# A change to a kernel

A Trainium2 kernel in raw Bass. Each change is traced through the code before it is run; then its result is given, and at the end why.

## The inputs

From the reference program:

~~~python
D_MODEL = 1024
BATCH = 1
SEQ = 256
DEPTH = 2
N_A_LAYERS = DEPTH // 2
N_B_LAYERS = DEPTH - N_A_LAYERS
N_DENSE = (DEPTH + 1) // 2
N_MOE = DEPTH // 2
SSM_WIDTH = D_MODEL
SSM_GROUP = 16
SSM_GROUPS = SSM_WIDTH // SSM_GROUP
SSM_STATE = 64
SSM_CHUNK = 128
DT_MIN = 1e-3
DT_MAX = 1e-1
N_HEADS = 8
QK_NOPE_DIM = 128
QK_ROPE_DIM = 64
V_HEAD_DIM = 128
QK_HEAD_DIM = QK_NOPE_DIM + QK_ROPE_DIM
Q_LORA_RANK = 384
KV_LORA_RANK = 256
ROPE_THETA = 10000.0
Q_BLOCK = 128
SOFTMAX_SCALE = QK_HEAD_DIM ** -0.5
D_FF = 2816
N_EXPERTS = 8
TOP_K = 2
EXPERT_FF = 3584
MOE_BLOCK = 128
NORM_EPS = 1e-6
kernel_name = 'hybrid_s5_mla_moe_yoco'
~~~

The reference program's inputs, by name, type and shape:

~~~text
x: float32 [1, 256, 1024]
c: float32 [1, 1024]
positions: int32 [1, 256]
ada_w: float32 [2, 1024, 6144]
ada_b: float32 [2, 6144]
norm_mix_pre: float32 [2, 1024]
norm_mix_post: float32 [2, 1024]
norm_ffn_pre: float32 [2, 1024]
norm_ffn_post: float32 [2, 1024]
ssm_w_in: float32 [1, 1024, 1024]
ssm_log_step: float32 [1, 64]
ssm_a_re: float32 [1, 64, 64]
ssm_a_im: float32 [1, 64, 64]
ssm_b_re: float32 [1, 64, 64, 16]
ssm_b_im: float32 [1, 64, 64, 16]
ssm_c_re: float32 [1, 64, 16, 64]
ssm_c_im: float32 [1, 64, 16, 64]
ssm_d: float32 [1, 1024]
ssm_w_out: float32 [1, 1024, 2048]
kv_ada_w: float32 [1024, 2048]
kv_ada_b: float32 [2048]
kv_norm: float32 [1024]
mla_w_dkv: float32 [1024, 320]
mla_kv_norm: float32 [256]
mla_w_ukv: float32 [256, 2048]
mla_w_dq: float32 [1, 1024, 384]
mla_q_norm: float32 [1, 384]
mla_w_uq: float32 [1, 384, 1536]
mla_w_o: float32 [1, 1024, 1024]
ffn_w_gu: float32 [1, 1024, 5632]
ffn_w_down: float32 [1, 2816, 1024]
moe_router: float32 [1, 1024, 8]
moe_w_gu: float32 [1, 8, 1024, 7168]
moe_w_down: float32 [1, 8, 3584, 1024]
~~~

## The kernel

This version passes the check below. Parts that the changes do not touch are left out, as marked.

~~~python
import concourse.bass as bass
from concourse import mybir
from contextlib import ExitStack
import numpy as np
FP32 = mybir.dt.float32
FP32R = mybir.dt.float32r
I32 = mybir.dt.int32
U32 = mybir.dt.uint32
ALU = mybir.AluOpType
ACT = mybir.ActivationFunctionType
AX = mybir.AxisListType
P = 128
D = 1024
T = 256
TB = T // P
KD = D // P
BANK = 512
# ... lines 18 to 22 left out
PAIRS_KT = PAIRS // KD
CHUNK = 128
WORK = 14000
HEADS, NOPE, ROPE, VD = 8, 128, 64, 128
# ... lines 27 to 32 stand in the diff
E_GROUPS = EFF // FG
SLOTS_E = P
ITEMS = EXPERTS + 3
E_TILES = E_GROUPS + E_GROUPS // 2
QUARTER = WCOLS // 4
Q_OUT = 0
Q_FFN = 4 * 4
Q_EXP = Q_FFN + 4 * 16 + 2
E_QUARTERS = 4 * E_TILES
SPLIT0 = WORK - 8 * QUARTER
C_ID, C_MASK, C_TRI, C_ONES, C_IOTA, C_FREQ = 0, 128, 256, 384, 512, 640
C_STEP = 672
C_N = 800
V_MIXPRE, V_MIXPOST, V_FFNPRE, V_FFNPOST = 0, 16, 32, 48
V_KVNORM, V_KVLORA, V_QNORM, V_SSMD, V_ADAB, V_C = 64, 72, 74, 77, 85, 197
# ... lines 48 to 79 left out
    tiles = [("ada", i, WCOLS) for i in range(4)]
# ... lines 81 to 90 left out
    tiles += [("wo", i, WCOLS) for i in range(2)]
    return tiles
def build(nc, a, out):
    ctx = ExitStack()
    sems = {}
    def S(name):
        if name not in sems:
            sems[name] = ctx.enter_context(nc.semaphore(name))
        return sems[name]
    at_byte = {}
    def sb(name, cols, dt=FP32, rows=P):
        at_byte[name] = -(-nc.sbuf_base // 32) * 32
        return ctx.enter_context(nc.sbuf_tensor(name, [rows, cols], dt))
    TILES = tile_list()
    N0 = len(TILES)
    AT = {(w, i): n for n, (w, i, _) in enumerate(TILES)}
    SUMMED = [AT["ada", t] for t in DVE_ADA]
    def tile_done(n):
        if n in SUMMED:
            return S("ada_summed"), SUMMED.index(n) + 1
        return S("tile_used"), n + 1 - sum(m < n for m in SUMMED)
    with ctx:
        ring = sb("ring", SLOTS * WCOLS)
        cons = sb("cons", C_N)
# ... lines 115 to 130 left out
        idx8 = sb("idx8", TB * 8, U32)
        reg_i = sb("reg_i", 16, I32)
# ... lines 133 to 139 left out
        psum = ctx.enter_context(nc.psum_tensor("psum", [P, 8 * BANK], FP32))
        ident = cons[:, C_ID:C_ID + P]
        ones = cons[:, C_ONES:C_ONES + P]
        iota = cons[:, C_IOTA:C_IOTA + P]
        def bank(b, o=0, n=BANK, p0=0, p1=P):
            return psum[p0:p1, b * BANK + o:b * BANK + o + n]
# ... lines 146 to 148 left out
            def take(self, n):
                self.at += n
                assert self.at <= WORK, self.at
                return work[:, self.at - n:self.at]
# ... lines 153 to 155 left out
        def cols(ap, o, n=1):
            return ap[:, o:o + n]
# ... lines 158 to 171 left out
        sums = [cols(g_im, 0, BANK), cols(g_im, BANK, BANK), tabs[1][0], tabs[1][1], cols(g_im, 0, BANK)]
# ... lines 173 to 186 left out
        krT = m.take(T)
        cqT = m.take(3 * T)
        kT = m.take(HEADS * T)
        vv = m.take(TB * HEADS * VD)
# ... lines 191 to 198 stand in the diff
        m = Area()
        e_sg = m.take(2 * FG)
        e_h = m.take(2 * FG)
        e_hi, e_lo = (rounded(f"e_{n}", "work", m.skip(4 * P), 4 * P) for n in ("hi", "lo"))
        xe_hi, xe_lo = (rounded(f"xe_{n}", "work", m.skip(KD * P), KD * P) for n in ("hi", "lo"))
        pm = m.take(TB * P)
        pT = rounded("pT_e", "work", m.skip(T), T)
# ... lines 206 to 208 left out
        acc = hT
        lg = m.take(TB * 8)
        mx = m.take(TB * 8)
        ixf = m.take(TB * 8)
# ... lines 213 to 219 stand in the diff
        eid = m.take(8)
        silu_tab = m.take(1)
        assert m.at <= SPLIT0
        block = ctx.enter_context(nc.Block())
# ... lines 224 to 227 left out
        NORMS = {"mix0": 0, "mix0p": 4, "ffn0": 8, "ffn0p": 12, "mix1": 16, "kvl": 20, "ql": 24,
                 "mix1p": 28, "ffn1": 32, "ffn1p": 36}
        SQUARED = {"mix0": 1, "ffn0": 2, "ffn0p": 4, "mix1": 5, "kvl": 6, "ql": 7, "mix1p": 9, "ffn1": 10, "ffn1p": 11}
        NORMED = {"mix0": 1, "ffn0": 2, "mix1": 3, "kvl": 5, "ql": 7, "ffn1": 8}
        TURNED = ["mix0", "ffn0", "mix1", "ffn1"]
        MODULATED = ["mix0", "ffn0", "mix1", "kv", "ffn1"]
        RESIDUALS = ["mix0p", "ffn0p", "mix1p", "ffn1p"]
        ACT_SLICES, DVE_SLICES = (0, 1, 4, 5), (2, 3, 6, 7)
        @block.sync
        def _(sp):
            sp.dma_start(vec[:, :], a["vec"]).then_inc(S("vec_loaded"), 16)
            sp.dma_start(cons[:, :], a["cons"]).then_inc(S("cons_loaded"), 16)
            sp.dma_start(x[:, :].rearrange("p (b d) -> p b d", b=TB),
                         a["x"].rearrange("(b p) d -> p b d", p=P)).then_inc(S("x_loaded"), 16)
            for n, (w, i, c) in enumerate(TILES):
                if n >= SLOTS:
                    sp.wait_ge(*tile_done(n - SLOTS))
# ... lines 245 to 249 left out
            def expert_tiles(j, e):
                for t in range(E_TILES):
                    kind, g = tile_order(E_GROUPS)[t]
                    n = N0 + t
                    sp.wait_ge(S("tile_used"), tile_done(n - SLOTS)[1] + E_TILES * j)
                    src = a["e_gu"][e, g, :, :] if kind == "gu" else a["e_dn"][e, g, :, :]
                    sp.dma_start(tile(n), src).then_inc(S(f"tile_loaded{n % SLOTS}"), 16)
            with sp.Fori(0, EXPERTS) as j:
                expert_tiles(j, j)
            sp.wait_ge(S("items_ready"), 1)
            n_items = sp.value_load(reg_i[0:1, 0:1], min_val=EXPERTS, max_val=ITEMS)
# ... lines 261 to 271 left out
        def _(act):
# ... lines 273 to 276 left out
            def squares(tag, src, junk, wait, n, src1=None):
# ... lines 278 to 280 left out
                act.activation(junk, src, ACT.Square, accum_out=cols(stat, k)).then_inc(S("squares"), 1)
# ... lines 282 to 285 left out
            def normed(tag):
                k = NORMS[tag] + 2
                act.wait_ge(S("rstd"), k // 4 + 1)
                act.activation(cols(xn, D, D), cols(x, D, D), ACT.Copy, scale=cols(stat, k + 1)
                               ).then_inc(S("normed_act"), 1)
            def modulate(turned, scale, shift, dst):
                for k in ACT_SLICES:
                    act.wait_ge(S("turned"), 4 * TURNED.index(turned) + k // 2 + 1)
                    act.activation(cols(dst, k * T, T), bank(k // 2, (k % 2) * T, T), ACT.Identity,
                                   scale=cols(mcol, scale + k), bias=cols(adaC, shift + k)
                                   ).then_inc(S("mod_act"), 1)
            def ada_row(i, t):
                act.wait_ge(*tile_done(AT["ada", t]))
                if i >= 1:
                    act.wait_ge(S("ada_turned"), i)
                act.activation(rowbuf[0:1, :], bank(6 + i % 2, 0, BANK, 0, 1), ACT.Copy).then_inc(S("ada_row"), 1)
# ... lines 302 to 308 left out
            act.activation(q[5], q[3], ACT.Sin, scale=0.5).then_inc(S("theta_sin"), 1)
# ... lines 310 to 314 left out
            act.activation(cols(rope, 64, 64), rp[0], ACT.Sin, scale=TWO_PI).then_inc(S("rope_tab"), 1)
            act.activation(cols(rope, 0, 64), rp[1], ACT.Sin, scale=TWO_PI).then_inc(S("rope_tab"), 1)
            def tables(k):
# ... lines 318 to 324 left out
                act.activation(sin, ph_a, ACT.Sin, scale=TWO_PI).then_inc(S("table"), 1)
                act.activation(ph_b, ph_a, ACT.Abs).then_inc(S("phase_abs"), 1)
                act.wait_ge(S("phase_abs"), k + 1)
                act.activation(cos, ph_b, ACT.Sin, scale=-TWO_PI, bias=half_pi).then_inc(S("table"), 1)
            tables(0)
            act.wait_ge(S("blocks_loaded"), 16)
            act.activation(c_im, c_im, ACT.Copy, scale=-1.0).then_inc(S("c_negated"), 1)
            act.wait_ge(*tile_done(AT["w_in", 1]))
            for k in ACT_SLICES:
                act.activation(cols(hT, k * T, T), bank(k // 2, (k % 2) * T, T), ACT.Copy).then_inc(S("u_act"), 1)
            act.wait_ge(S("bb_turned"), 4)
            act.activation(bbT[1], psum[:, 6 * BANK:8 * BANK], ACT.Copy).then_inc(S("bbT_im"), 1)
            act.activation(cn_re, c_re, ACT.Copy, scale=-1.0).then_inc(S("c_negated"), 1)
# ... lines 338 to 354 left out
            def split(q0, n, o, quarters, j=0, first=0):
                for i in range(first, quarters):
                    qn = q0 + i
                    if i == first:
                        act.wait_ge(S(f"tile_loaded{n % SLOTS}"), 16 * (n // SLOTS + 1) + j * 16 * (E_TILES // SLOTS))
                    if qn >= 4:
                        act.wait_ge(S("quarter_used"), qn - 3 + j * E_QUARTERS)
                    act.activation(w_hi[qn % 4][:, :], tile(n, i * QUARTER, QUARTER), ACT.Copy
                                   ).then_inc(S("w_hi"), 1)
            split(Q_OUT, AT["w_out", 0], 0, 4)
            for i in range(4):
                if i < 3:
                    split(Q_OUT + 4 * (i + 1), AT["w_out", i + 1], 0, 4)
# ... lines 368 to 373 left out
                for b in range(TB if i >= 1 else 0):
# ... lines 375 to 377 left out
                    act.activation(cols(f_h, b * FG, FG), cols(zz, b * D + (i - 1) * FG, FG), ACT.Square,
                                   accum_out=cols(z_squares, 4 * b + i - 1)).then_inc(S("z_squares"), 1)
            act.activation(cols(tab_junk, 10), cols(ones, 0), ACT.Sqrt)
            root("mix0p")
            split(Q_FFN, AT["ffn_gu", 0], 0, 4)
            squares("ffn0", cols(x, 0, D), cols(hsT, 0, D), "residual_pool", 1)
            normed("ffn0")
            act.wait_ge(S("gates"), 2)
# ... lines 386 to 393 stand in the diff
                wide = blocks_ * P
                def used(kind, g):
                    return q0 + quarters_before(groups, kind, g) + (4 if kind == "gu" else 2) + j * E_QUARTERS
                def part(kind, g, i0=0, i1=4):
                    q1 = q0 + quarters_before(groups, kind, g)
                    if kind == "gu":
                        split(q1, n0 + place(groups, kind, g), 0, i1, j, i0)
                    else:
                        h = 2 * (g % 2)
                        split(q1 - h, n0 + place(groups, kind, g // 2), 0, h + 2, j, h)
                def silu(g):
                    act.wait_ge(S("quarter_used"), used("gu", g))
                    for b in range(blocks_):
                        if blocks_ == 2:
                            if g >= 1:
                                act.wait_ge(S(tag + "_h"), 2 * g - 1 + b)
                            src, dst = bank(2 * (g % 2) + b, 0, FG), cols(sg, b * FG, FG)
                        else:
                            if g >= 2:
                                act.wait_ge(S(tag + "_h"), g - 1 + j * groups)
                            src, dst = bank(g % 2, 0, FG), cols(sg, (g % 2) * FG, FG)
                        act.activation(dst, src, ACT.Silu).then_inc(S(tag + "_silu"), 1)
                def turned(g):
# ... lines 417 to 419 left out
                    act.activation(h_hi[:, (g % 2) * 2 * wide:(g % 2 + 1) * 2 * wide],
                                   bank(TURN_BANK[blocks_][g % 2], 0, 2 * wide),
                                   ACT.Copy).then_inc(S(tag + "_hi"), 1)
# ... lines 423 to 431 left out
                for g in range(groups):
# ... lines 433 to 442 left out
                    if g + 2 == groups and blocks_ == 1:
                        item_tokens(j + 1)
            swiglu("f", TB, F_GROUPS, f_hi, f_sg, AT["ffn_gu", 0], Q_FFN, 0)
# ... lines 446 to 448 left out
            normed("mix1")
# ... lines 450 to 453 left out
            for k in range(2):
                act.wait_ge(S("ckv_turned"), 1)
                act.activation(cols(ckvT, k * T, T), bank(2, k * T, T), ACT.Copy, scale=cols(vec, V_KVLORA + k)
                               ).then_inc(S("ckvT"), 1)
            squares("ql", cols(cq, 0, QLORA), cols(xn, 0, QLORA), "cq", 1)
            for k in range(3):
                act.wait_ge(S("cq_turned"), 1)
                act.activation(cols(cqT, k * T, T), psum[:, 3 * BANK + k * T:3 * BANK + (k + 1) * T], ACT.Copy,
                               scale=cols(vec, V_QNORM + k)).then_inc(S("cqT"), 1)
            for i in range(8):
                act.wait_ge(S("kq"), i + 1)
                dst = kT if i < 4 else qT
# ... lines 466 to 489 stand in the diff
                    act.activation(cols(xeT, k * P, P), psum[:, 6 * BANK + k * P:6 * BANK + (k + 1) * P],
                                   ACT.Identity, scale=cols(mcol, 32 + k), bias=cols(adaC, 48 + A_SHF + k)
                                   ).then_inc(S("xe_act"), 1)
                act.wait_ge(S("xe_act"), 4 * j + 4)
                act.activation(xe_hi[:, 0:BANK], cols(xeT, 0, BANK), ACT.Copy).then_inc(S("xe_hi"), 1)
                act.wait_ge(S("xe_dve"), 4 * j + 4)
                act.activation(xe_hi[:, BANK:D], cols(xeT, BANK, BANK), ACT.Copy).then_inc(S("xe_hi"), 1)
            def gated_result(j):
                act.wait_ge(S("quarter_used"), Q_EXP + E_QUARTERS * j)
                act.wait_ge(S("gate_s"), j + 1)
# ... lines 500 to 505 stand in the diff
                    swiglu("e", 1, E_GROUPS, e_hi, e_sg, N0, Q_EXP, j)
                with act.Else():
                    act.nop()
            gated_result(n_items)
            squares("ffn1p", cols(acc, 0, D), cols(hsT, 0, D), "experts_done", 1)
        @block.gpsimd
        def _(pool):
            def phases(k):
                if k >= 1:
                    pool.wait_ge(S("table"), 2 * k)
                step_ = cols(cons, C_STEP, CHUNK).unsqueeze(1).broadcast_to([P, PAIRS_KT, CHUNK])
                pool.tensor_tensor(ph_a.rearrange("p (q t) -> p q t", t=CHUNK),
                                   turns[:, PAIRS_KT * k:PAIRS_KT * (k + 1)].unsqueeze(2)
                                   .broadcast_to([P, PAIRS_KT, CHUNK]), step_, ALU.mult
                                   ).then_inc(S("phase_step"), 1)
                pool.wait_ge(S("phase_step"), 2 * k + 1)
                pool.tensor_scalar(ph_b, ph_a, MAGIC, MAGIC, ALU.add, ALU.subtract).then_inc(S("phase_step"), 1)
                pool.wait_ge(S("phase_step"), 2 * k + 2)
                pool.tensor_tensor(ph_a, ph_a, ph_b, ALU.subtract).then_inc(S("phase"), 1)
# ... lines 525 to 539 left out
            for i in range(3):
                pool.wait_ge(S("scaled"), i + 1)
                src = (zz, hsT, hsT)[i]
                pool.tensor_tensor(cols(x, 0, D), cols(x, 0, D), cols(src, 0, D), ALU.add
                                   ).then_inc(S("residual_pool"), 1)
            pool.wait_ge(S("items_ready"), 1)
            n_items = pool.value_load(reg_i[0:1, 0:1], min_val=EXPERTS, max_val=ITEMS)
            def item_tokens(j):
                for c in range(2):
                    pool.wait_ge(S("xe_hi"), 2 * j + c + 1)
                    pool.tensor_tensor(xe_lo[:, c * BANK:(c + 1) * BANK], cols(xeT, c * BANK, BANK),
                                       xe_hi[:, c * BANK:(c + 1) * BANK], ALU.subtract).then_inc(S("xe_lo"), 1)
# ... lines 552 to 558 left out
        def _(dve):
            chained = [0]
            def link(ins):
                chained[0] += 1
                ins.then_inc(S("dve_chain"), 1)
                dve.wait_ge(S("dve_chain"), chained[0])
            def mean_root(tag, width, src=None, junk=None, meanwhile=lambda: None):
                k = NORMS[tag]
                if src is not None:
                    link(dve.scalar_tensor_tensor(junk, src, 1.0, src, ALU.mult, ALU.mult,
                                                  accum_out=cols(stat, k + 1)))
# ... lines 570 to 575 left out
                dve.reciprocal(cols(stat, k + 2, 2), cols(stat, k, 2)).then_inc(S("rstd"), 1)
                dve.wait_ge(S("rstd"), k // 4 + 1)
            def normed(tag):
                mean_root(tag, D, cols(x, D, D), cols(xn, D, D))
                dve.tensor_scalar(cols(xn, 0, D), cols(x, 0, D), cols(stat, NORMS[tag] + 2), None, ALU.mult
                                  ).then_inc(S("normed"), 1)
            def latent_normed(tag, src, width, step):
                mean_root(tag, width, cols(src, step, width), cols(xn, 512, width))
                for b in range(TB):
                    dve.tensor_scalar(cols(src, b * step, width), cols(src, b * step, width),
                                      cols(stat, NORMS[tag] + 2 + b), None, ALU.mult).then_inc(S("normed"), 1)
            def modulate(turned, scale, shift, dst):
                for k in DVE_SLICES:
                    dve.wait_ge(S("turned"), 4 * TURNED.index(turned) + k // 2 + 1)
                    dve.tensor_scalar(cols(dst, k * T, T), bank(k // 2, (k % 2) * T, T), cols(mcol, scale + k),
                                      cols(adaC, shift + k), ALU.mult, ALU.add).then_inc(S("mod_dve"), 1)
# ... lines 592 to 634 left out
            dve.memset(half_pi, float(np.pi / 2)).then_inc(S("half_pi"), 1)
# ... lines 636 to 702 left out
            dve.wait_ge(*tile_done(AT["w_in", 1]))
# ... lines 704 to 713 left out
            def slice_sum(t):
                dve.wait_ge(S("sum_turned"), DVE_ADA.index(t))
# ... lines 716 to 767 left out
            def split(q0, n, quarters, j=0, first=0, last=True):
                for i in range(first, quarters):
                    qn = q0 + i
                    dve.wait_ge(S("w_hi"), qn + 1 + j * E_QUARTERS)
                    ins = dve.tensor_tensor(w_lo[qn % 4][:, :], tile(n, i * QUARTER, QUARTER), w_hi[qn % 4][:, :],
                                            ALU.subtract)
                    ins.then_inc(S("w_lo"), 1)
                if last:
                    dve.wait_ge(S("w_lo"), q0 + quarters + j * E_QUARTERS)
                    dve.nop().then_inc(S("tile_used"), 1)
            for k in range(KD):
# ... lines 779 to 781 left out
                dve.tensor_tensor(s_lo[:, k * T:(k + 1) * T], cols(hT, k * T, T), s_hi[:, k * T:(k + 1) * T],
                                  ALU.subtract).then_inc(S("s_lo"), 1)
            split(Q_OUT, AT["w_out", 0], 4)
            ada_cols(4, ADA_TILES, ADA_TILES - len(DVE_ADA), len(DVE_ADA))
            for dst, scale, gain in ((8, A_SCF, V_FFNPRE), (16, 48 + A_SCM, V_MIXPRE + 8), (24, A_KV + 8, V_KVNORM),
                                     (32, 48 + A_SCF, V_FFNPRE + 8)):
                gains(dst, scale, gain).then_inc(S("mcols"), 1)
# ... lines 789 to 793 left out
            for i in range(4):
                if i < 3:
                    split(Q_OUT + 4 * (i + 1), AT["w_out", i + 1], 4)
# ... lines 797 to 801 left out
            for b in range(TB):
                last = cols(zz, b * D + 3 * FG, FG)
                link(dve.scalar_tensor_tensor(cols(f_h, 2 * FG + b * FG, FG), last, 1.0, last, ALU.mult, ALU.mult,
                                              accum_out=cols(z_squares, 4 * b + 3)))
            dve.wait_ge(S("z_squares"), 3 * TB)
            link(dve.reduce_sum(cols(stat, NORMS["mix0p"], TB), z_squares[:, :].rearrange("p (b i) -> p b i", b=TB), AX.X))
# ... lines 808 to 821 stand in the diff
                    q1 = q0 + quarters_before(groups, kind, g)
                    if kind == "gu":
                        split(q1, n0 + place(groups, kind, g), i1, j, i0, i1 == 4)
                    else:
                        h = 2 * (g % 2)
                        split(q1 - h, n0 + place(groups, kind, g // 2), h + 2, j, h, g % 2 == 1 or g == groups - 1)
# ... lines 828 to 835 left out
                def turned(g):
                    dve.wait_ge(S(tag + "_hi"), g + 1 + j * groups)
                    o = (g % 2) * 2 * wide_
                    dve.tensor_tensor(h_lo[:, o:o + 2 * wide_], bank(TURN_BANK[blocks_][g % 2], 0, 2 * wide_),
                                      h_hi[:, o:o + 2 * wide_], ALU.subtract).then_inc(S(tag + "_lo"), 1)
# ... lines 841 to 877 left out
            def turn(dst1, dst2, x1, x2, b, lead, t1, t2):
                c_, s_ = cols(rope, b * HALF, HALF), cols(rope, 64 + b * HALF, HALF)
                if lead:
                    c_, s_ = (v_.unsqueeze(1).broadcast_to([P, lead, HALF]) for v_ in (c_, s_))
# ... lines 882 to 898 left out
            dve.tensor_copy(krT, bank(3, 0, T)).then_inc(S("krT"), 1)
            latent_normed("ql", cq, QLORA, QLORA)
            for i in range(TB * 2):
                dve.wait_ge(S("v_kv"), i + 1)
                dve.tensor_copy(cols(vv, i * BANK, BANK), bank(4 + i)).then_inc(S("vv"), 1)
            heads = lambda ap, o: ap.rearrange("p (h d) -> p h d", h=HEADS)[:, :, o:o + HALF]
            rt = [cols(xn, i * 256, 256).rearrange("p (h d) -> p h d", h=HEADS) for i in range(2)]
            for b in range(TB):
                dve.wait_ge(S("qr_"), b + 1)
                dst = cols(qr, b * 512, 512)
                turn(heads(dst, 0), heads(dst, HALF), heads(bank(4 + b), 0), heads(bank(4 + b), HALF), b, HEADS,
                     rt[0], rt[1])
                dve.nop().then_inc(S("qr"), 1)
# ... lines 912 to 1001 stand in the diff
                    dve.tensor_scalar(cols(xeT, k * P, P), psum[:, 6 * BANK + k * P:6 * BANK + (k + 1) * P],
                                      cols(mcol, 32 + k), cols(adaC, 48 + A_SHF + k), ALU.mult, ALU.add
                                      ).then_inc(S("xe_dve"), 1)
            def item_places(j):
                for b in range(TB):
                    col = b * (ITEMS + 1) + j
                    col = slice(col, col + 1) if isinstance(j, int) else bass.ds(col, 1)
# ... lines 1009 to 1014 stand in the diff
                dve.tensor_copy(gate_s, bank(3, 0, 1)).then_inc(S("gate_s"), 1)
            def gated_result(j):
                dve.wait_ge(S("quarter_used"), Q_EXP + E_QUARTERS * j)
# ... lines 1018 to 1021 left out
                dve.scalar_tensor_tensor(ye_lo[:, BANK:D], bank(5), gate_s, ye_hi[:, BANK:D], ALU.mult,
                                         ALU.subtract).then_inc(S("ye_lo"), 1)
                dve.wait_ge(S("ye_hi"), j + 1)
                dve.scalar_tensor_tensor(ye_lo[:, 0:BANK], bank(4), gate_s, ye_hi[:, 0:BANK], ALU.mult,
                                         ALU.subtract).then_inc(S("ye_lo"), 1)
            def add_result(j):
                for i in range(4):
                    dve.wait_ge(S("combined"), 4 * j + i + 1)
# ... lines 1030 to 1039 stand in the diff
                    dve.memset(tmp8, 0.0)
                with dve.Else():
                    dve.nop()
            gated_result(n_items)
            add_result(n_items)
            dve.nop().then_inc(S("experts_done"), 1)
            mean_root("ffn1p", D, cols(acc, D, D), cols(hsT, D, D))
            dve.wait_ge(S("gates"), 4)
            for b in range(TB):
                k = NORMS["ffn1p"] + 2
                link(dve.scalar_tensor_tensor(cols(acc, b * D, D), cols(acc, b * D, D), cols(stat, k + b),
                                              psum[:, 0:2 * BANK], ALU.mult, ALU.mult))
                dve.tensor_tensor(cols(x, b * D, D), cols(x, b * D, D), cols(acc, b * D, D), ALU.add
                                  ).then_inc(S("result"), 1)
        @block.tensor
        def _(pe):
            def turned(tag, src):
                for k in range(KD):
                    for b in range(TB):
                        if k == 0:
                            pe.wait_ge(*((S("normed"), NORMED[tag]) if b == 0 else
# ... lines 1061 to 1087 left out
            def modulated(tag):
                pe.wait_ge(S("mod_act"), 4 * MODULATED.index(tag) + 4)
                pe.wait_ge(S("mod_dve"), 4 * MODULATED.index(tag) + 4)
            def gates(i, b0):
                for k in range(KD):
                    mm = pe.matmul(bank(b0 + k // 4, (k % 4) * P, P), cols(gcol, i * KD + k).broadcast_to([P, P]),
                                   ident, start=True, stop=True)
# ... lines 1095 to 1241 left out
            for tag, name, done, width in (("kv", "dkv", "ckr", KVLORA + ROPE), ("mix1", "dq", "cq_", QLORA)):
                src = hsT if tag == "kv" else hT
# ... lines 1244 to 1254 left out
            for _ in range(2):
                pe.nop().then_inc(S("tile_used"), 1)
            W3 = KVLORA + 2 * ROPE
            pe.wait_ge(S("normed"), NORMED["kvl"])
# ... lines 1259 to 1263 left out
            pe.wait_ge(S("normed"), NORMED["ql"])
            pe.wait_ge(S("krT"), 1)
# ... lines 1266 to 1270 left out
            for i in range(8):
# ... lines 1272 to 1274 left out
                src = ckvT if key else cqT
# ... lines 1276 to 1278 left out
                if i == 4:
# ... lines 1280 to 1288 left out
                    pe.wait_ge(S("vv"), 4)
                    pe.nop().then_inc(S("tile_used"), 1)
# ... lines 1291 to 1293 left out
                for h in range(2):
                    for k in range(kk):
                        mm = pe.matmul(bank(i % 2, h * T, T), tile(n, k * width + (2 * (i % 4) + h) * P, P),
                                       cols(src, k * T, T), start=(k == 0), stop=(k == kk - 1))
                mm.then_inc(S("kq"), 1)
            pe.wait_ge(S("kq_out"), 8)
            pe.nop().then_inc(S("tile_used"), 1)
            n = AT["uqr", 0]
# ... lines 1302 to 1308 left out
            pe.nop().then_inc(S("tile_used"), 1)
            for b in range(TB):
                for k in range(4):
                    mm = pe.transpose(bank(6 + b, k * P, P), cols(qr, b * 512 + k * P, P), ident)
# ... lines 1313 to 1349 stand in the diff
            tile_wait(pe, n + 1)
            for b in range(TB):
                for c in range(2):
                    for k in range(KD):
                        mm = pe.matmul(bank(4 + 2 * b + c), cols(oT, k * T + b * P, P),
# ... lines 1355 to 1361 left out
            for b in range(TB):
# ... lines 1363 to 1365 left out
                mm.then_inc(S("logits"), 1)
            pe.wait_ge(S("chosen"), 1)
            tri = cols(cons, C_TRI, P)
            m0, m1 = cols(msel, 0, 8), cols(msel, 8, 8)
            for dst, parts in ((0, ((tri, m0),)), (8, ((tri, m1), (ones, m0))), (16, ((ones, m0), (ones, m1)))):
# ... lines 1371 to 1378 stand in the diff
                    for b in range(TB):
                        mm = pe.matmul(psum[:, 6 * BANK + k * P:6 * BANK + (k + 1) * P],
                                       cols(xn, b * D + k * P, P), cols(pm, b * P, P),
                                       start=(b == 0), stop=(b == TB - 1))
                    if k % 4 == 3:
                        mm.then_inc(S("dispatched"), 1)
            def turn_places(j):
                for b in range(TB):
                    pe.transpose(bank(2, b * P, P), cols(pm, b * P, P), ident)
# ... lines 1388 to 1391 left out
            def combine(j):
                pe.wait_ge(S("ye_lo"), 2 * (j + 1))
                pe.wait_ge(S("pT_e"), j + 1)
                for i in range(4):
                    b, c = divmod(i, 2)
                    for part in (ye_hi, ye_lo):
                        mm = pe.matmul(bank(COMB[i]), pT[:, b * P:(b + 1) * P], part[:, c * BANK:(c + 1) * BANK],
# ... lines 1399 to 1404 stand in the diff
                    swiglu("e", 1, E_GROUPS, xe_hi, xe_lo, P, e_h, e_hi, e_lo, Q_EXP, j)
                with pe.Else():
                    pe.nop()
            gates(3, 0)
            combine(n_items)
# ... lines 1410 to 1460 left out
        "ffn_gu": column_tiles(paired(i["ffn_w_gu"][0], DFF), BANK),
# ... lines 1462 to 1467 left out
        "wo": row_tiles(i["mla_w_o"][0], 512),
# ... lines 1469 to 1482 left out
~~~

## The check

Each version is built for the chip and then run in the instruction-level simulator with its race detector on. The run must end, and the outputs must be finite and agree with the reference within bounds. A version can fail by a data race, a semaphore race, a deadlock, NaN or inf, wrong values, a read of memory that it has not written, or a refusal by the build. The simulator fills memory that was never written with NaN and refuses most reads of bytes that still belong to an earlier tile.

## Change 1, to the kernel above

~~~diff
--- before.py
+++ after.py
@@ -27,6 +27,7 @@
 QLORA, KVLORA = 384, 256
 SCALE = float((NOPE + ROPE) ** -0.5)
 HALF = ROPE // 2
+STEPS = [(0, 0, 4, P), (0, 4, 4, P)] + [(1, h, 2, 2 * P) for h in range(0, HEADS, 2)]
 DFF, EXPERTS, EFF = 2816, 8, 3584
 FG = 256
 F_GROUPS = DFF // FG
@@ -191,8 +192,8 @@
         qT = m.take(HEADS * T)
         qr = m.take(TB * HEADS * ROPE)
         qrT = m.take(4 * T)
-        sc_ = m.take(2 * T)
-        probT = m.take(2 * T)
+        sc_ = m.take(2 * BANK)
+        probT = m.take(2 * BANK)
         ratmp = m.take(256)
         smx = m.take(64)
         oT = hsT
@@ -213,7 +214,7 @@
         oh1, oh2, msel, gsel, posn = (m.take(TB * 8) for _ in range(5))
         gg = m.take(3 * TB)
         cnt, over, incl, rank, ones8 = (m.take(8) for _ in range(5))
-        sel = m.take(3 * 8)
+        sel, tmp24 = m.take(3 * 8), m.take(3 * 8)
         tmp8 = m.take(8)
         posj = m.take(TB * (ITEMS + 1))
         gj = m.take(TB * (ITEMS + 1))
@@ -386,8 +387,10 @@
             act.activation(cols(zz, 0, D), psum[:, 4 * BANK:6 * BANK], ACT.Copy).then_inc(S("gate_row"), 1)
             modulate("ffn0", 8, A_SHF, hT)
             for k in range(KD):
-                act.wait_ge(S("mod_act"), 8)
-                act.wait_ge(S("mod_dve"), 8)
+                if k in ACT_SLICES:
+                    act.wait_ge(S("mod_act"), 4 + ACT_SLICES.index(k) + 1)
+                else:
+                    act.wait_ge(S("mod_dve"), 4 + DVE_SLICES.index(k) + 1)
                 act.wait_ge(S("turned"), 8)
                 act.activation(s_hi[:, k * T:(k + 1) * T], cols(hT, k * T, T), ACT.Copy).then_inc(S("s_hi"), 1)
             def swiglu(tag, blocks_, groups, h_hi, sg, n0, q0, j):
@@ -466,24 +469,29 @@
                 act.activation(cols(dst, (i % 4) * 2 * T, 2 * T), bank(i % 2), ACT.Copy).then_inc(S("kq_out"), 1)
             act.wait_ge(S("gates"), 3)
             act.activation(cols(xn, D, D), psum[:, 6 * BANK:8 * BANK], ACT.Copy).then_inc(S("gate_row"), 1)
-            for i in range(TB * HEADS):
-                act.wait_ge(S("score_max"), i + 1)
-                nk = P * (i // HEADS + 1)
-                act.activation(cols(sc_, (i % 2) * T, nk), cols(sc_, (i % 2) * T, nk), ACT.Exp, scale=SCALE,
-                               bias=cols(smx, 16 + i), accum_out=cols(smx, 32 + i)).then_inc(S("score_exp"), 1)
-                act.wait_ge(S("p_turned"), i + 1)
-                act.activation(cols(probT, (i % 2) * T, nk), bank(2 + i % 2, 0, nk), ACT.Copy).then_inc(S("pT"), 1)
-            act.wait_ge(*tile_done(AT["wo", 1]))
+            def exps(s):
+                blk, h0, n, nk = STEPS[s]
+                act.wait_ge(S("score_max"), s + 1)
+                for h in range(n):
+                    sc = cols(sc_, (s % 2) * BANK + h * nk, nk)
+                    i = blk * HEADS + h0 + h
+                    act.activation(sc, sc, ACT.Exp, scale=SCALE, bias=cols(smx, 16 + i), accum_out=cols(smx, 32 + i)
+                                   ).then_inc(S("score_exp"), 1)
+            exps(0)
+            for s in range(len(STEPS)):
+                if s + 1 < len(STEPS):
+                    exps(s + 1)
+                act.wait_ge(S("p_turned"), s + 1)
+                if s >= 2:
+                    act.wait_ge(S("o"), s - 1)
+                act.activation(cols(probT, (s % 2) * BANK, BANK), bank(2 + s % 2), ACT.Copy).then_inc(S("pT"), 1)
             squares("mix1p", psum[:, 4 * BANK:6 * BANK], cols(hsT, 0, D), *tile_done(AT["wo", 1]),
                     psum[:, 6 * BANK:8 * BANK])
             squares("ffn1", cols(x, 0, D), cols(xn, 0, D), "residual_pool", 3)
             normed("ffn1")
             modulate("ffn1", 32, 48 + A_SHF, hT)
-            for b in range(TB):
-                act.wait_ge(S("top_gap"), b + 1)
-                act.activation(cols(gg, b), cols(gg, b), ACT.Exp).then_inc(S("gap_exp"), 1)
-            act.wait_ge(S("items_ready"), 1)
-            n_items = act.value_load(reg_i[0:1, 0:1], min_val=EXPERTS, max_val=ITEMS)
+            act.wait_ge(S("top_gap"), 1)
+            act.activation(cols(gg, 0, TB), cols(gg, 0, TB), ACT.Exp).then_inc(S("gap_exp"), 1)
             def item_tokens(j):
                 act.wait_ge(S("dispatched"), 2 * j + 1)
                 for k in range(KD // 2):
@@ -500,6 +508,8 @@
                 act.wait_ge(S("xe_lo"), 2 * (j + 1))
                 act.activation(ye_hi[:, 0:BANK], bank(4), ACT.Copy, scale=gate_s).then_inc(S("ye_hi"), 1)
             item_tokens(0)
+            act.wait_ge(S("items_ready"), 1)
+            n_items = act.value_load(reg_i[0:1, 0:1], min_val=EXPERTS, max_val=ITEMS)
             with act.Fori(0, ITEMS) as j:
                 with act.If(j < n_items):
                     act.activation(silu_tab, cols(cact, 0), ACT.Silu)
@@ -808,14 +818,14 @@
             mean_root("mix0p", D)
             dve.wait_ge(S("gates"), 1)
             residual("mix0p", [cols(zz, b * D, D) for b in range(TB)], psum[:, 6 * BANK:8 * BANK], zz)
+            normed("ffn0")
             split(Q_FFN, AT["ffn_gu", 0], 2, last=False)
-            normed("ffn0")
-            split(Q_FFN, AT["ffn_gu", 0], 4, first=2)
             modulate("ffn0", 8, A_SHF, hT)
             for k in range(KD):
                 dve.wait_ge(S("s_hi"), KD + k + 1)
                 dve.tensor_tensor(s_lo[:, k * T:(k + 1) * T], cols(hT, k * T, T), s_hi[:, k * T:(k + 1) * T],
                                   ALU.subtract).then_inc(S("s_lo"), 1)
+            split(Q_FFN, AT["ffn_gu", 0], 4, first=2)
             def swiglu(tag, blocks_, groups, h_, h_hi, h_lo, sg, n0, q0, j):
                 wide_ = blocks_ * P
                 def part(kind, g, i0=0, i1=4):
@@ -912,90 +922,47 @@
             for b in range(TB):
                 dve.wait_ge(S("qr_turned"), b + 1)
                 dve.tensor_copy(cols(qrT, b * 512, 512), bank(6 + b)).then_inc(S("qrT"), 1)
-            def out_head(i):
-                blk, h = divmod(i, HEADS)
-                dve.wait_ge(S("o"), i + 1)
-                dve.tensor_copy(cols(oT, h * T + blk * P, P), bank(4 + i % 2, 0, P)).then_inc(S("oT"), 1)
-            for i in range(TB * HEADS):
-                blk = i // HEADS
-                nk = P * (blk + 1)
-                dve.wait_ge(S("score"), i + 1)
-                s_ = cols(sc_, (i % 2) * T, nk)
-                if i >= 2:
-                    dve.wait_ge(S("p_turned"), i - 1)
-                dg = cols(sc_, (i % 2) * T + blk * P, P)
-                link(dve.tensor_tensor(dg, bank(i % 2, blk * P, P), cols(cons, C_MASK, P), ALU.add))
+            def step_max(s):
+                blk, h0, n, nk = STEPS[s]
+                i = blk * HEADS + h0
+                dve.wait_ge(S("score"), s + 1)
+                if s >= 2:
+                    dve.wait_ge(S("p_turned"), s - 1)
+                sc = cols(sc_, (s % 2) * BANK, BANK).rearrange("p (h t) -> p h t", h=n)
+                ps = bank(s % 2).rearrange("p (h t) -> p h t", h=n)
                 if blk:
-                    link(dve.tensor_copy(cols(sc_, (i % 2) * T, P), bank(i % 2, 0, P)))
-                link(dve.reduce_max(cols(smx, i), s_, AX.X))
-                dve.tensor_scalar(cols(smx, 16 + i), cols(smx, i), -SCALE, None, ALU.mult
+                    link(dve.tensor_copy(sc[:, :, 0:P], ps[:, :, 0:P]))
+                link(dve.tensor_tensor(sc[:, :, nk - P:nk], ps[:, :, nk - P:nk],
+                                       cols(cons, C_MASK, P).unsqueeze(1).broadcast_to([P, n, P]), ALU.add))
+                link(dve.reduce_max(cols(smx, i, n), sc, AX.X))
+                dve.tensor_scalar(cols(smx, 16 + i, n), cols(smx, i, n), -SCALE, None, ALU.mult
                                   ).then_inc(S("score_max"), 1)
-                dve.wait_ge(S("score_exp"), i + 1)
-                link(dve.reciprocal(cols(smx, 48 + i), cols(smx, 32 + i)))
-                dve.tensor_scalar(s_, s_, cols(smx, 48 + i), None, ALU.mult).then_inc(S("probs"), 1)
-                if i >= 1:
-                    out_head(i - 1)
-            out_head(TB * HEADS - 1)
-            dve.wait_ge(*tile_done(AT["wo", 1]))
+            def step_probs(s):
+                blk, h0, n, nk = STEPS[s]
+                i = blk * HEADS + h0
+                dve.wait_ge(S("score_exp"), sum(st[2] for st in STEPS[:s + 1]))
+                link(dve.reciprocal(cols(smx, 48 + i, n), cols(smx, 32 + i, n)))
+                sc = cols(sc_, (s % 2) * BANK, BANK).rearrange("p (h t) -> p h t", h=n)
+                dve.tensor_tensor(sc, sc, cols(smx, 48 + i, n).unsqueeze(2).broadcast_to([P, n, nk]), ALU.mult
+                                  ).then_inc(S("probs"), 1)
+            def step_out(s):
+                blk, h0, n, nk = STEPS[s]
+                dve.wait_ge(S("o"), s + 1)
+                dve.tensor_copy(oT.rearrange("p (h t) -> p h t", t=T)[:, h0:h0 + n, blk * P:(blk + 1) * P],
+                                bank(4 + s % 2, 0, n * P).rearrange("p (h t) -> p h t", h=n)).then_inc(S("oT"), 1)
+            step_max(0)
+            for s in range(len(STEPS)):
+                if s + 1 < len(STEPS):
+                    step_max(s + 1)
+                step_probs(s)
+                if s >= 1:
+                    step_out(s - 1)
+            step_out(len(STEPS) - 1)
             mean_root("mix1p", D)
             dve.wait_ge(S("gate_row"), 2)
             residual("mix1p", y_, cols(xn, D, D), hsT)
             normed("ffn1")
             modulate("ffn1", 32, 48 + A_SHF, hT)
-            dve.wait_ge(S("logits"), 2)
-            link(dve.memset(acc[:, :], 0.0))
-            link(dve.memset(ones8, 1.0))
-            link(dve.tensor_copy(lg, bank(4, 0, TB * 8)))
-            iota8 = cols(iota, 0, 8)
-            for b in range(TB):
-                o = b * 8
-                link(dve.max(cols(mx, o, 8), cols(lg, o, 8)))
-                link(dve.max_index(cols(idx8, o, 8), cols(mx, o, 8), cols(lg, o, 8)))
-                link(dve.tensor_copy(cols(ixf, o, 8), cols(idx8, o, 8)))
-                link(dve.tensor_scalar(cols(oh1, o, 8), iota8, cols(ixf, o), None, ALU.is_equal))
-                link(dve.tensor_scalar(cols(oh2, o, 8), iota8, cols(ixf, o + 1), None, ALU.is_equal))
-                link(dve.tensor_tensor(cols(msel, o, 8), cols(oh1, o, 8), cols(oh2, o, 8), ALU.add))
-                dve.tensor_tensor(cols(gg, b), cols(mx, o + 1), cols(mx, o), ALU.subtract).then_inc(S("top_gap"), 1)
-            dve.wait_ge(S("top_gap"), 2)
-            dve.nop().then_inc(S("chosen"), 1)
-            for b in range(TB):
-                o = b * 8
-                dve.wait_ge(S("gap_exp"), b + 1)
-                link(dve.tensor_scalar(cols(gg, TB + b), cols(gg, b), 1.0, None, ALU.add))
-                link(dve.reciprocal(cols(gg, TB + b), cols(gg, TB + b)))
-                link(dve.tensor_tensor(cols(gg, 2 * TB + b), cols(gg, TB + b), cols(gg, b), ALU.mult))
-                link(dve.tensor_scalar(cols(gsel, o, 8), cols(oh1, o, 8), cols(gg, TB + b), None, ALU.mult))
-                link(dve.scalar_tensor_tensor(cols(gsel, o, 8), cols(oh2, o, 8), cols(gg, 2 * TB + b),
-                                              cols(gsel, o, 8), ALU.mult, ALU.add))
-            dve.wait_ge(S("places"), 1)
-            link(dve.tensor_copy(cnt, bank(5, 2 * 8, 8)))
-            link(dve.scalar_tensor_tensor(posn, bank(5, 0, TB * 8), 1.0, msel, ALU.add, ALU.mult))
-            link(dve.tensor_scalar(over, cnt, float(P), None, ALU.is_gt))
-            link(dve.tensor_tensor_scan(incl, ones8, over, 0.0, ALU.mult, ALU.add))
-            link(dve.tensor_tensor(rank, incl, over, ALU.subtract))
-            link(dve.memset(eid, 0.0))
-            link(dve.tensor_scalar(cols(eid, 0), cols(incl, 7), float(EXPERTS), None, ALU.add))
-            for r in range(3):
-                link(dve.tensor_scalar(cols(sel, r * 8, 8), rank, float(r), None, ALU.is_equal))
-                link(dve.tensor_tensor(cols(sel, r * 8, 8), cols(sel, r * 8, 8), over, ALU.mult))
-                link(dve.tensor_tensor(tmp8, cols(sel, r * 8, 8), iota8, ALU.mult))
-                link(dve.reduce_sum(cols(eid, 1 + r), tmp8, AX.X))
-            link(dve.memset(posj, -1.0))
-            link(dve.memset(gj, 0.0))
-            for b in range(TB):
-                o = b * (ITEMS + 1)
-                link(dve.tensor_scalar(cols(posj, o, 8), cols(posn, b * 8, 8), -1.0, None, ALU.add))
-                link(dve.tensor_copy(cols(gj, o, 8), cols(gsel, b * 8, 8)))
-                for r in range(3):
-                    link(dve.tensor_tensor(tmp8, cols(sel, r * 8, 8), cols(posn, b * 8, 8), ALU.mult))
-                    link(dve.reduce_sum(cols(posj, o + 8 + r), tmp8, AX.X))
-                    link(dve.tensor_scalar(cols(posj, o + 8 + r), cols(posj, o + 8 + r), -1.0 - P, None, ALU.add))
-                    link(dve.tensor_tensor(tmp8, cols(sel, r * 8, 8), cols(gsel, b * 8, 8), ALU.mult))
-                    link(dve.reduce_sum(cols(gj, o + 8 + r), tmp8, AX.X))
-            link(dve.tensor_copy(reg_i[:, 0:1], cols(eid, 0)))
-            link(dve.tensor_copy(reg_i[:, 8:11], cols(eid, 1, 3)))
-            dve.nop().then_inc(S("items_ready"), 1)
-            n_items = dve.value_load(reg_i[0:1, 0:1], min_val=EXPERTS, max_val=ITEMS)
             def item_tokens(j):
                 dve.wait_ge(S("dispatched"), 2 * j + 2)
                 for k in range(KD // 2, KD):
@@ -1009,6 +976,65 @@
                     dve.tensor_scalar(cols(pm, b * P, P), iota, posj[:, col], None, ALU.is_equal
                                       ).then_inc(S("places_of_item"), 1)
                     dve.tensor_copy(cols(gate_t, b), gj[:, col]).then_inc(S("places_of_item"), 1)
+            dve.wait_ge(S("logits"), 2)
+            link(dve.memset(acc[:, :], 0.0))
+            link(dve.memset(ones8, 1.0))
+            link(dve.tensor_copy(lg, bank(4, 0, TB * 8)))
+            by_block = lambda ap: ap.rearrange("p (b e) -> p b e", b=TB)
+            iota8 = cols(iota, 0, 8)
+            iota8b = iota8.unsqueeze(1).broadcast_to([P, TB, 8])
+            for b in range(TB):
+                link(dve.max(cols(mx, b * 8, 8), cols(lg, b * 8, 8)))
+                link(dve.max_index(cols(idx8, b * 8, 8), cols(mx, b * 8, 8), cols(lg, b * 8, 8)))
+            gap = gg[:, 0:TB]
+            dve.tensor_tensor(gap.unsqueeze(2), by_block(mx)[:, :, 1:2], by_block(mx)[:, :, 0:1], ALU.subtract
+                              ).then_inc(S("top_gap"), 1)
+            link(dve.tensor_copy(ixf, idx8[:, :]))
+            for dst, c in ((oh1, 0), (oh2, 1)):
+                link(dve.tensor_tensor(by_block(dst), iota8b, by_block(ixf)[:, :, c:c + 1].broadcast_to([P, TB, 8]),
+                                       ALU.is_equal))
+            dve.tensor_tensor(msel, oh1, oh2, ALU.add).then_inc(S("chosen"), 1)
+            dve.wait_ge(S("chosen"), 1)
+            dve.wait_ge(S("gap_exp"), 1)
+            gate1, gate2 = cols(gg, TB, TB), cols(gg, 2 * TB, TB)
+            link(dve.tensor_scalar(gate1, gap, 1.0, None, ALU.add))
+            link(dve.reciprocal(gate1, gate1))
+            link(dve.tensor_tensor(gate2, gate1, gap, ALU.mult))
+            link(dve.tensor_tensor(by_block(gsel), by_block(oh1), gate1.unsqueeze(2).broadcast_to([P, TB, 8]),
+                                   ALU.mult))
+            link(dve.tensor_tensor(by_block(ixf), by_block(oh2), gate2.unsqueeze(2).broadcast_to([P, TB, 8]),
+                                   ALU.mult))
+            link(dve.tensor_tensor(gsel, gsel, ixf, ALU.add))
+            by_item = lambda ap: ap.rearrange("p (b i) -> p b i", b=TB)
+            link(dve.memset(posj, -1.0))
+            link(dve.memset(gj, 0.0))
+            link(dve.tensor_copy(by_item(gj)[:, :, 0:8], by_block(gsel)))
+            dve.wait_ge(S("places"), 1)
+            link(dve.scalar_tensor_tensor(posn, bank(5, 0, TB * 8), 1.0, msel, ALU.add, ALU.mult))
+            link(dve.tensor_scalar(by_item(posj)[:, :, 0:8], by_block(posn), -1.0, None, ALU.add))
+            item_places(0)
+            link(dve.tensor_copy(cnt, bank(5, 2 * 8, 8)))
+            link(dve.tensor_scalar(over, cnt, float(P), None, ALU.is_gt))
+            link(dve.tensor_tensor_scan(incl, ones8, over, 0.0, ALU.mult, ALU.add))
+            link(dve.tensor_tensor(rank, incl, over, ALU.subtract))
+            link(dve.tensor_scalar(cols(eid, 0), cols(incl, 7), float(EXPERTS), None, ALU.add))
+            by_rank = lambda ap: ap.rearrange("p (r e) -> p r e", r=3)
+            over_rank = lambda ap: ap.unsqueeze(1).broadcast_to([P, 3, 8])
+            link(dve.tensor_tensor(by_rank(sel), over_rank(rank), cols(iota, 0, 3).unsqueeze(2)
+                                   .broadcast_to([P, 3, 8]), ALU.is_equal))
+            link(dve.tensor_tensor(by_rank(sel), by_rank(sel), over_rank(over), ALU.mult))
+            link(dve.tensor_tensor(by_rank(tmp24), by_rank(sel), over_rank(iota8), ALU.mult))
+            link(dve.reduce_sum(cols(eid, 1, 3), by_rank(tmp24), AX.X))
+            link(dve.tensor_copy(reg_i[:, 0:1], cols(eid, 0)))
+            dve.tensor_copy(reg_i[:, 8:11], cols(eid, 1, 3)).then_inc(S("items_ready"), 1)
+            dve.wait_ge(S("items_ready"), 1)
+            item_tokens(0)
+            for b in range(TB):
+                for dst, src in ((posj, posn), (gj, gsel)):
+                    link(dve.tensor_tensor(by_rank(tmp24), by_rank(sel), over_rank(cols(src, b * 8, 8)), ALU.mult))
+                    link(dve.reduce_sum(cols(dst, b * (ITEMS + 1) + 8, 3), by_rank(tmp24), AX.X))
+            link(dve.tensor_scalar(by_item(posj)[:, :, 8:11], by_item(posj)[:, :, 8:11], -1.0 - P, None, ALU.add))
+            n_items = dve.value_load(reg_i[0:1, 0:1], min_val=EXPERTS, max_val=ITEMS)
             def turned_places(j):
                 dve.wait_ge(S("places_turned"), j + 1)
                 dve.tensor_copy(pT[:, :], bank(2, 0, T)).then_inc(S("pT_e"), 1)
@@ -1030,10 +1056,8 @@
                     dve.tensor_tensor(cols(acc, i * BANK, BANK), cols(acc, i * BANK, BANK), bank(COMB[i]),
                                       ALU.add).then_inc(S("added"), 1)
                 dve.wait_ge(S("added"), 4 * (j + 1))
-            item_places(0)
             dve.tensor_scalar(pT[:, :], cols(cons, 0, T), 0.0, None, ALU.mult).then_inc(S("pT_e"), 1)
             dve.memset(gate_s, 0.0).then_inc(S("gate_s"), 1)
-            item_tokens(0)
             with dve.Fori(0, ITEMS) as j:
                 with dve.If(j < n_items):
                     swiglu("e", 1, E_GROUPS, e_h, e_hi, e_lo, e_sg, N0, Q_EXP, j)
@@ -1313,37 +1337,44 @@
                 mm.then_inc(S("qr_turned"), 1)
             pe.wait_ge(S("qrT"), 2)
             gates(2, 6)
-            def scores(i):
-                blk, h = divmod(i, HEADS)
-                nk = P * (blk + 1)
-                if i >= 2:
-                    pe.wait_ge(S("score_max"), i - 1)
-                pe.matmul(bank(i % 2, 0, nk), cols(qT, h * T + blk * P, P), cols(kT, h * T, nk),
-                          start=True, stop=False)
-                r = slice(64 * (h % 2), 64 * (h % 2) + 64)
-                pe.matmul(bank(i % 2, 0, nk), qrT[r, blk * 512 + (h // 2) * P:blk * 512 + (h // 2 + 1) * P],
-                          krT[r, 0:nk], start=False, stop=True).then_inc(S("score"), 1)
-            def attend(i):
-                blk, h = divmod(i, HEADS)
-                pe.wait_ge(S("probs"), i + 1)
-                if i >= 2:
-                    pe.wait_ge(S("pT"), i - 1)
-                for kb in range(blk + 1):
-                    mm = pe.transpose(bank(2 + i % 2, kb * P, P), cols(sc_, (i % 2) * T + kb * P, P), ident)
+            def scores(s):
+                blk, h0, n, nk = STEPS[s]
+                if s >= 2:
+                    pe.wait_ge(S("score_max"), s - 1)
+                for h in range(h0, h0 + n):
+                    dst = bank(s % 2, (h - h0) * nk, nk)
+                    pe.matmul(dst, cols(qT, h * T + blk * P, P), cols(kT, h * T, nk), start=True, stop=False)
+                    r = slice(64 * (h % 2), 64 * (h % 2) + 64)
+                    mm = pe.matmul(dst, qrT[r, blk * 512 + (h // 2) * P:blk * 512 + (h // 2 + 1) * P],
+                                   krT[r, 0:nk], start=False, stop=True)
+                mm.then_inc(S("score"), 1)
+            def turn_probs(s):
+                blk, h0, n, nk = STEPS[s]
+                pe.wait_ge(S("probs"), s + 1)
+                if s >= 2:
+                    pe.wait_ge(S("pT"), s - 1)
+                for c in range(BANK // P):
+                    mm = pe.transpose(bank(2 + s % 2, c * P, P), cols(sc_, (s % 2) * BANK + c * P, P), ident)
                 mm.then_inc(S("p_turned"), 1)
-                pe.wait_ge(S("pT"), i + 1)
-                if i >= 2:
-                    pe.wait_ge(S("oT"), i - 1)
-                for kb in range(blk + 1):
-                    mm = pe.matmul(bank(4 + i % 2, 0, P), cols(vv, kb * D + h * VD, VD),
-                                   cols(probT, (i % 2) * T + kb * P, P), start=(kb == 0), stop=(kb == blk))
+            def attend(s):
+                blk, h0, n, nk = STEPS[s]
+                pe.wait_ge(S("pT"), s + 1)
+                if s >= 2:
+                    pe.wait_ge(S("oT"), s - 1)
+                for h in range(n):
+                    for kb in range(blk + 1):
+                        mm = pe.matmul(bank(4 + s % 2, h * P, P), cols(vv, kb * D + (h0 + h) * VD, VD),
+                                       cols(probT, (s % 2) * BANK + (h * (blk + 1) + kb) * P, P),
+                                       start=(kb == 0), stop=(kb == blk))
                 mm.then_inc(S("o"), 1)
             scores(0)
-            for i in range(TB * HEADS):
-                if i + 1 < TB * HEADS:
-                    scores(i + 1)
-                attend(i)
-            pe.wait_ge(S("oT"), TB * HEADS)
+            scores(1)
+            for s in range(len(STEPS)):
+                turn_probs(s)
+                if s + 2 < len(STEPS):
+                    scores(s + 2)
+                attend(s)
+            pe.wait_ge(S("oT"), len(STEPS))
             n = AT["wo", 0]
             pe.wait_ge(S("gate_row"), 2)
             tile_wait(pe, n)
@@ -1371,8 +1402,6 @@
                 for i, (l, r) in enumerate(parts):
                     mm = pe.matmul(bank(5, dst, 8), l, r, start=(i == 0), stop=(i == len(parts) - 1))
             mm.then_inc(S("places"), 1)
-            pe.wait_ge(S("items_ready"), 1)
-            n_items = pe.value_load(reg_i[0:1, 0:1], min_val=EXPERTS, max_val=ITEMS)
             def dispatch(j):
                 pe.wait_ge(S("places_of_item"), 4 * (j + 1))
                 for k in range(KD):
@@ -1399,6 +1428,8 @@
                                        start=(part is ye_hi), stop=(part is ye_lo))
                     mm.then_inc(S("combined"), 1)
             dispatch(0)
+            pe.wait_ge(S("items_ready"), 1)
+            n_items = pe.value_load(reg_i[0:1, 0:1], min_val=EXPERTS, max_val=ITEMS)
             with pe.Fori(0, ITEMS) as j:
                 with pe.If(j < n_items):
                     pe.wait_ge(S("xe_lo"), 2 * (j + 1))
~~~

### Trace

1. Hunks in order.
 - `STEPS`: six steps (block, first head, heads, keys).
 - `sc_`, `probT`: 512 to 1024 columns each. `tmp24`: 24 new columns.
 - ACT ffn0: per-slice waits on `mod_act`/`mod_dve` before `s_hi`.
 - ACT attention: `exps` by step, `probT` from banks 2/3, a `wo` wait dropped, one `top_gap`/`gap_exp`.
 - ACT: `items_ready` and `value_load` move after `item_tokens(0)`.
 - DVE ffn0: `normed` before the split, second half of the split after `s_lo`.
 - DVE attention: `step_max`, `step_probs`, `step_out`; `wo` wait dropped.
 - DVE router: batched, with `item_places(0)` and `item_tokens(0)` moved inside it.
 - PE: `scores`, `turn_probs`, `attend` by step; `dispatch(0)` before `items_ready`.

2. Space. `sc_` and `probT` add 1024 columns to an area capped at `WORK = 14000`. From `krT` on: 256+768+2048+2048+2048+1024+1024+1024+1024+256+64 = 11584. What comes before `krT` is in lines left out, so the total cannot be formed. About 2400 columns remain for it. Latents sized by `W3` (768), `cq` (768) and `ckvT` (512) would make 13632, which would fit, but this is not proved. `tmp24` adds only 24 columns, and its assert against `SPLIT0` also rests on lines left out.

3. ffn0 slices. `MODULATED.index("ffn0")` is 1, so the counts run 5..8. Slice 0 waits `mod_act` 5, slice 5 waits 8; slice 2 waits `mod_dve` 5, slice 7 waits 8. Each names the increment of the instruction that wrote that slice of `hT`. DVE `s_lo` waits `s_hi` KD+k+1, which also covers its own `hT` writes.
 Can PE now write bank 0 or 1 before every modulate read is over? The waits of the f-matmuls are left out. By program order the first `s_lo` of ffn0 follows all four DVE modulates, while the first `s_hi` follows all four ACT ones. The Trainium skill's PSUM page calls those two queues strict FIFO. A residual doubt remains here.

4. ffn0 split order. DVE `normed("ffn0")` needs ACT's `squares("ffn0")`, which stands after ACT's split of quarters 16..19. Those wait `quarter_used` 13..16, that is the w_out quarters, whose `w_lo` DVE issued earlier. ACT's split of quarters 16..19 waits on nothing from the moved DVE half. `first=2` with the default `last=True` gives the one `tile_used`. No cycle among the printed lines.

5. Attention schedule by hand.
 - DVE: max0, max1, probs0, max2, probs1, out0, and so on. ACT: exps0, exps1, pT0, exps2, pT1. PE: scores0, scores1, turn0, scores2, attend0, turn1, scores3, attend1.
 - First trip: max1 needs `score` 2, issued at once. probs0 needs `score_exp` 4, from exps0 after `score_max` 1. turn0 needs `probs` 1. max2 needs `score` 3 and `p_turned` 1; scores2 needs only `score_max` 1.
 - probs1 needs `score_exp` 8 (exps1, `score_max` 2). out0 needs `o` 1, from attend0 after `pT` 1, and ACT issues pT0 after exps1.
 - Middle, s=2: exps3 needs `score_max` 4, from max3 before probs2. max3 needs `score` 4 and `p_turned` 2. turn2 needs `probs` 3 and `pT` 1. `score_exp` for probs2 is 10.
 - Last, s=5: turn5 needs `probs` 6 and `pT` 4; attend5 needs `pT` 6 and `oT` 4. `score_exp` totals 16, and PE ends on `oT` 6. The order is live.

6. Reuse in attention. `sc_` half s%2 is rewritten by max(s) after `p_turned` s-1, that is after turn(s-2). Score bank s%2: `score_max` s-1. Banks 2/3: `pT` s-1. `probT`: ACT waits `o` s-1, so attend(s-2) has read it. Banks 4/5: `oT` s-1. Two steps apart everywhere, each with its own wait.

7. Indices. Block 0: four runs of 128. Block 1: two runs of 256, transposed as chunks 2h+kb; `attend` reads `(h * (blk + 1) + kb) * P`, which agrees. V uses `(h0 + h) * VD`. The mask lands on `nk - P:nk`, and for block 1 the first 128 keys are copied first. The `smx` columns stay under 64. `oT` is cut as 8x256, matching the old `h * T + blk * P`. `oT` is `hsT`, whose definition is left out; `.rearrange` on it should be legal, whether it is a slice or a tensor.
 Several start=True groups share a bank, but each ends before the next opens. The skill's PSUM page says a start clears bits and not data, so finished heads survive. DVE's mask add has one PSUM input, which is allowed.

8. Dropped `wo` waits. ACT's `squares("mix1p", ..., *tile_done(AT["wo", 1]), ...)` still takes the wait. DVE's first use of banks 4..7 is `residual`, behind `mean_root("mix1p", D)`. `SQUARED` has 9 for mix1p; the wait's own line is left out, but with no `src` the means have no other source. ACT's squares then order DVE after PE.

9. Router, values. `mx` is sorted per block, so columns 1 and 0 give the gap. `ixf` is copied, read by both `is_equal`s, then reused for `oh2*gate2`, all linked. `msel` carries `chosen`, waited before any read. `gsel` is the same sum as before. `eid` is no longer cleared, but only columns 0..3 are read and all are written. `sel` is (rank==r)*over, and r comes from iota 0..2. `posj` 8:11 gets sum-1-P, and column 11 keeps -1 from the memset.

10. `item_places(0)` reads columns 0 and 12 of `posj` and `gj`. Both were written by linked instructions (`by_item(gj)[:, :, 0:8]` and the `-1.0` add), so neither the later 8:11 columns nor unwritten bytes are touched. PE's `dispatch(0)` needs `places_of_item` 4, which this call makes. It writes banks 6/7 while DVE reads `cnt` from bank 5: different banks. PE next writes bank 5 in the experts, after `items_ready`, which follows the `cnt` copy.

11. Moved waits. ACT `item_tokens(0)` waits `dispatched` 1, then `xe_dve` 4. DVE supplies those after `items_ready` 1, from its own linked copy. DVE waits `dispatched` 2, from PE, which no longer waits on `items_ready` before it. No cycle. On ACT and PE the `value_load` still follows an `items_ready` wait and precedes its `Fori`. Does ACT's earlier write of `xeT`/`xe_hi` meet DVE's live scratch? The printed takes are disjoint; `xeT`'s place is left out.

12. Weighing. Nothing printed fails. Open points, all in lines left out: the work-area total, PE's f-matmul waits, and where `xeT` lies. The riskiest new access is the `probT` overwrite two steps on, closed by `act.wait_ge(S("o"), s - 1)`; next is the early dispatch, closed by `pe.wait_ge(S("places_of_item"), 4 * (j + 1))`. The forecast is a pass.

Verdict before the run: it passes the check (chance of passing: 77 in 100).

### Result

The version failed with a data race.

~~~text
PsumBankConflict: PSUM bank conflict (core 0): PE WRITE(psum) and the earlier PE WRITE(psum) both use PSUM bank 0, partitions 0-31, and nothing orders them: the earlier instruction is PE instruction #1688 and engine PE is only synchronized with PE instructions through #1678. PSUM collision: two Tensor Engine matmuls from different row tiles (stationary operands at SBUF partitions 0 and 64, tiling mode 64x128) write the same PSUM bank quadrant (partitions 0-127 and 0-127) without ordering. The PE array runs different row tiles of one tiling mode concurrently; on trn2 this is NRT error 1004 (PSUM_COLLISION) at 4 or more fp32 columns per matmul and silently wrong sums at 1-2 columns.
Prior Instruction I-6057 :  PE Matmult out=[dt.float32@psum_set:[[4096, 128], [1, 128]]] in=[dt.float32@work_set+2048:[[14000, 64], [1, 128]], dt.float32@work_set+10240:[[14000, 64], [1, 128]]] start_tensor_calc=False stop_tensor_calc=True tile_size=(64, 128) tile_position=(0, 0) 
Current Instruction I-6059 :  PE Matmult out=[dt.float32@psum_set+128:[[4096, 128], [1, 128]]] in=[dt.float32@work_set+898048:[[14000, 64], [1, 128]], dt.float32@work_set+906240:[[14000, 64], [1, 128]]] start_tensor_calc=False stop_tensor_calc=True tile_size=(64, 128) tile_position=(64, 0) 
~~~

## Trying a fix

The message pairs two PE writes to bank 0 in `scores(0)`. The earlier one, I-6057 (PE instruction #1688), is head 0's rope product: position (0, 0), columns 0 to 127. The current one, I-6059, is head 1's: position (64, 0), output at `psum_set+128`. Its operand offset differs by 896000, which is 64 rows of 14000, so `64 * (h % 2)` picks the other row tile. Formerly bank `i % 2` held one head of fixed parity; the new loop over `dst = bank(s % 2, (h - h0) * nk, nk)` puts both parities into one bank. Queue order does not separate row tiles, and disjoint columns do not help. A repair must complete each head before the next one in its bank. Counting `score` per head supplies that without reordering heads or `smx` columns. Across steps `score_max` already orders the bank. Every step has the slip; no other printed matmul slices half the rows.

~~~diff
--- before.py
+++ after.py
@@ -926,5 +926,5 @@
                 blk, h0, n, nk = STEPS[s]
                 i = blk * HEADS + h0
-                dve.wait_ge(S("score"), s + 1)
+                dve.wait_ge(S("score"), sum(st[2] for st in STEPS[:s + 1]))
                 if s >= 2:
                     dve.wait_ge(S("p_turned"), s - 1)
@@ -1343,4 +1343,6 @@
                     pe.wait_ge(S("score_max"), s - 1)
                 for h in range(h0, h0 + n):
+                    if h > h0:
+                        pe.wait_ge(S("score"), sum(st[2] for st in STEPS[:s]) + h - h0)
                     dst = bank(s % 2, (h - h0) * nk, nk)
                     pe.matmul(dst, cols(qT, h * T + blk * P, P), cols(kT, h * T, nk), start=True, stop=False)
@@ -1348,5 +1350,5 @@
                     mm = pe.matmul(dst, qrT[r, blk * 512 + (h // 2) * P:blk * 512 + (h // 2 + 1) * P],
                                    krT[r, 0:nk], start=False, stop=True)
-                mm.then_inc(S("score"), 1)
+                    mm.then_inc(S("score"), 1)
             def turn_probs(s):
                 blk, h0, n, nk = STEPS[s]
~~~

Each later head of a step now starts after the previous head's rope matmul has completed, so opposite row tiles never overlap in a bank. The counts for DVE become 4, 8, 10, 12, 14 and 16, matching 16 increments. PE waits only for its own already issued increments, so no cycle arises, and no semaphore or space is added. What remains is a fault hidden behind this one, in the router or in early dispatch, where some placements stand in left-out lines. Chance of passing: 83 in 100.

The patched version passed the check.

The run confirms that per-head completion waits remove the conflict, with 16 `score` increments; the patched version was not run on a chip. It cures the fault. It also holds back the next head's full-array matmul, though a wait before the rope matmul could suffice. The try said that a repair must complete each head before the next one in its bank, which is too strict: only writes from different row tiles need that. Another place to mend is therefore `STEPS`: heads of one parity per step, with the head indices in `scores`, `attend` and `step_out` and the columns of `smx` changed to match.

## Why change 1 failed

The rule that decides is in the message and on the Trainium skill's PSUM page: different row tiles may not access one bank at the same time, and software must order them.

The old kernel had the same `r = slice(...)`, protected by `bank(i % 2, 0, nk)`: even heads used bank 0 and odd heads bank 1.

The page measured error 1004 for such writes. Head 1's full-array matmul is issued between this pair, however, and the run does not show whether that separates them on a chip, so harm there is not proved.

The trace in hindsight. Step 7 went wrong: "Several start=True groups share a bank, but each ends before the next opens." It checked the written bits and the saved data only, and took issue order as enough for writes from one engine. It never set `64 * (h % 2)` beside the new destination bank. Tracing heads 0 and 1 of step 0 against the old bank choice would have shown it.

Step 6 treated reuse between steps, where `score_max` does order the writes, and never reuse within a step. Step 12's "Nothing printed fails" falls with step 7. So do its claims that the open points all lie in lines left out and that the `probT` overwrite is the riskiest access: the fault lies in the printed `scores`.

Step 2's open total is settled by the message: the operands at 2048 and 10240 are 8192 apart, the printed distance from `krT` to `qrT`. The area therefore ends at 2048 + 11584 = 13632, under 14000.

To carry over. When a change packs several matmul outputs into one PSUM bank, list the start partition of every operand with fewer than 128 rows. Two row tiles of one tiling mode in one bank and quadrant need an ordering of their own, even on disjoint columns.
